# A change to a kernel

A Trainium2 kernel in raw Bass. Each change is traced through the code before it is run; then its result is given, and at the end why.

## The inputs

From the reference program:

~~~python
D_MODEL = 1024
BATCH = 1
SEQ = 256
DEPTH = 2
GRID_W = 64
CTX_LEN = 256
HEAD_DIM = 64
ATTN_HEADS = 8
KV_HEADS = 2
Q_PER_KV = ATTN_HEADS // KV_HEADS
ATTN_WIDTH = ATTN_HEADS * HEAD_DIM
KV_WIDTH = KV_HEADS * HEAD_DIM
WINDOW = 128
BLOCK = 128
FOURIER_GROUPS = 4
FOURIER_GROUP_DIM = 64
FOURIER_WIDTH = FOURIER_GROUPS * FOURIER_GROUP_DIM
CONV_GROUPS = 4
CONV_WIDTH = 256
CONV_TAPS = 3
MIX_WIDTH = ATTN_WIDTH + FOURIER_WIDTH + CONV_WIDTH
PROJ_SIZES = (ATTN_WIDTH, KV_WIDTH, KV_WIDTH, ATTN_WIDTH,
              FOURIER_WIDTH, FOURIER_WIDTH,
              CONV_WIDTH, CONV_WIDTH, CONV_WIDTH, CONV_WIDTH)
PROJ_WIDTH = 2 * ATTN_WIDTH + 2 * KV_WIDTH + 2 * FOURIER_WIDTH + 4 * CONV_WIDTH
ROPE_FREQS = HEAD_DIM // 4
ROPE_BASE = 10000.0
NORM_EPS = 1e-6
N_EVEN = (DEPTH + 1) // 2
N_ODD = DEPTH // 2
N_MOD = 9
D_FF = 2816
EPS = 1e-6
DA_HEADS = 4
DA_HD = 64
DA_VD = 2 * DA_HD
ML_HEADS = 4
ML_QK = 64
ML_V = 128
ML_CONV = 3
GLA_HEADS = 4
GLA_K = 128
CHUNK = 64
def setup_inputs(seed=0):
    out = dict(first_inputs(seed))
    for name, value in second_inputs(seed + 1).items():
        if name != "x":
            out[name + "_2"] = value
    return out
def setup_inputs(seed=0):
    import zlib
    import numpy as np
    out = dict(_drawn_inputs(seed))
    spreads = {}
    factors = {'b_mod': 3.092,
     'sink': 21.561,
     'conv_b': 8.0,
     'mlstm_conv_b_2': 3.831,
     'mlstm_norm_g_2': 3.322}
    for name, (base, spread) in spreads.items():
        noise = np.random.default_rng([zlib.crc32(name.encode()), seed]).standard_normal(out[name].shape)
        drawn = base * np.exp(spread * noise) if base else spread * noise
        out[name] = jnp.asarray(drawn.astype(out[name].dtype))
    for name, factor in factors.items():
        out[name] = (out[name] * factor).astype(out[name].dtype)
    return out
~~~

## The kernel

This version passes the check below. Parts that the changes do not touch are left out, as marked.

~~~python
import math
from contextlib import ExitStack
import numpy as np
import concourse.bass as bass
from concourse import mybir
F32 = mybir.dt.float32
U32 = mybir.dt.uint32
F32R = mybir.dt.float32r
ALU = mybir.AluOpType
ACT = mybir.ActivationFunctionType
AX = mybir.AxisListType
P = 128
# ... lines 13 to 17 left out
TT = NT // P
# ... lines 19 to 98 left out
        self.kind, self.rises, self.kw, self.start = kind, rises, kw, {}
# ... lines 100 to 118 left out
def plan():
# ... lines 120 to 129 left out
    def gemm(w, col0, n, evac, tok=(0, NT), src="h", ks=(KC,), row0=0, fed=True, peel=False, sumsq=None, hper=0, order=tuple(range(KC)), rises=None, **kw):
# ... lines 131 to 138 left out
        add("gemm", r, hper=hper, host=host, order=order, w=w, col0=col0, n=n, evac=evac, tok=tok, src=src, ks=ks,
# ... lines 140 to 156 left out
    add("setup", {"rows_T": 1, "rows_sb": 1, "s_ready": 2})
    add("load", {"tokens_T": KC, "rms_ready": 2, "diag_ready": 2, **{f"bank_free{b}": 1 for b in range(8)}})
    for l in range(DEPTH):
        both = l < DEPTH - 1
        nt = NT if both else SEQ
        if l == 0:
            opening()
            gemm(("w_in", l), 0, 4, "copy", dst=0, hper=2, paired=False)
            gemm(("w_in", l), 512, 4, "copy", dst=4, hper=2)
            gemm(("w_in", l), 1024, 6, "copy", dst=8, hper=4)
            add("gates", {"gates_done": 1}, nt=nt)
            gemm(("w_in", l), 1792, 8, "copy", dst=14, fed=False, hper=4)
            modvec(0, 0, (1,))
            modvec(0, 1, (0,))
        else:
            gemm(("w_in", l), 0, 4, "copy", tok=(0, nt), dst=0, extra="post_c",
                 rises={"rstd_ready": 1, "added": 4, "presq": 3, "pre_added": 2})
            gemm(("w_in", l), 768, 4, "copy", tok=(0, nt), dst=6, extra="sum_c", rises={"presq": 1, "ms_sum": 1, "rms_ready": 1, "diag_ready": 1})
            gemm(("w_in", l), 1280, 4, "copy", tok=(0, nt), dst=10, extra="pre_c", norm=(1, 0), first=0, done=(0, 0, 0),
                 rises={"rstd_ready": 1, "t_ready": 8, "hi_ready": 6, "h_ready": 4})
            add("gates", {"gates_done": 1}, nt=nt)
            gemm(("w_in", l), 1792, 4, "copy", tok=(0, nt), dst=14, extra="pre_c", norm=(1, 0), first=4, done=(8, 6, 4),
                 rises={"hi_ready": 2, "h_ready": 4})
            gemm(("w_in", l), 512, 2, "copy", dst=4)
            gemm(("w_in", l), 2304, 4, "copy", tok=(0, nt), dst=18, fed=False)
# ... lines 182 to 185 left out
        add("mix1", {"v_T": 1, "v_sb": 1, "k_swapped": 1, "roped": 1, "gates_done": 1, "scores_ready": na, "negmax_ready": na,
# ... lines 187 to 189 left out
        if both:
            gemm(("w_out", l), 0, 4, "post", tok=(0, nt), dst=0, l=l, sumsq="y", hper=4, order=OUT_ORDER, clear=True, adds=4,
                 rises={"sq_used": 4, "sums_clear": 1})
            host, hosted = take(4)
            add("cross", {**hosted, "unit_done": 4, "w_hi": 4, "w_ready": 4, "x_done": 4, **{f"bank_free{b}": 2 for b in range(4)}, "sq_ready": 8, "sq_used": 6,
                          "ms_sum": 3, "rms_ready": 3, "diag_ready": 3, "rstd_ready": 2, "added": 4, "presq": 4, "pre_added": 2, **HALF_H}, l=l, host=host)
        else:
            gemm(("w_out", l), 0, 4, "post", tok=(0, nt), dst=0, l=l, sumsq="y", hper=2, order=OUT_ORDER, clear=True, adds=4, extra="sum_ctx2", norm=(2, 0), first=-3, done=(0, 0, 0),
                 rises={"sq_used": 4, "sums_clear": 1, "ms_sum": 1, "rms_ready": 1, "diag_ready": 1, "rstd_ready": 1, "presq": 4, "pre_added": 2, "t_ready": 2})
            gemm(("w_out", l), 512, 4, "post", tok=(0, nt), dst=4, l=l, sumsq="y", order=OUT_ORDER, clear=False, adds=3, extra="pre_ctx2", norm=(2, 0),
                 first=1, done=(2, 0, 0), rises={"sq_used": 3, "t_ready": 6, "hi_ready": 8, "h_ready": 8})
            add("mask", {})
    for l in range(DEPTH):
        last = l == DEPTH - 1
        def seam(tail, start, norm, dst=None, segs=0, latent=False):
# ... lines 205 to 213 left out
            add("seam", r, start=start, norm=norm, dst=dst, segs=segs, host=host, latent=latent, **tail)
        def ffn(i, nt, hpers, after=None):
            w = ("ffn_w_in_2", l, i)
            if (l, i) == (0, 0):
                add("head", {"unit_done": 4, "w_hi": 4, "w_ready": 4, "c_done": 2, **{f"bank_free{b}": 1 for b in range(4)}, "ms_sum": 2, "rms_ready": 2,
                             "diag_ready": 2, "rstd_ready": 2, "added": 4, "presq": 4, "pre_added": 2, **HALF_H,
# ... lines 220 to 222 left out
            for half in range(2):
                if half == 0 and (l, i) != (1, 1):
                    gemm(w, 2 * P, 2 * FH - 4, "swiglu", tok=(0, nt), dst=2, hper=hpers[0])
                    if (l, i) == (0, 0):
                        modvec(1, 0, (0,), (1,))
                else:
                    gemm(w, half * FH * P, 2 * FH, "swiglu", tok=(0, nt), dst=0, hper=hpers[2 * half])
                w_down = dict(w=("ffn_w_out_2", l, i), src="g", ks=(6, 5), row0=half * FH, l=l, g=2 * i)
                if half and after:
                    gemm(w_down.pop("w"), 0, KC - 2, "resid", tok=(0, nt), sumsq="early", **w_down)
                    after(dict(w=("ffn_w_out_2", l, i), **w_down))
                else:
                    gemm(w_down.pop("w"), 0, KC, "resid", tok=(0, nt), sumsq="resid" if half else None,
                         fed=not (last and i and half), peel=i and half, hper=hpers[2 * half + 1], **w_down)
        w = ("even_w_in_2", 0) if l == 0 else ("odd_w_in_2", 0)
        def into_even(tail):
            modvec(1, 0, (1, 2))
            seam(tail, w, (0, 1), dst=0, segs=2)
        def into_last(tail):
            modvec(1, 1, (0, 1, 2))
            seam(tail, ("ffn_w_in_2", 1, 0), (1, 0))
        def into_odd(tail):
            seam(tail, w, (1, 1), dst=0, latent=True)
# ... lines 246 to 249 left out
        if l == 0:
            gemm(w, 512, 4, "copy", dst=4, hper=2)
            add("rotary", {"roped": 1, "lam_e": 1}, half=0)
            gemm(w, 1024, 2, "tok", dst="vda")
            add("rotary", {"roped": 1}, half=1)
            gemm(w, 1536, 4, "copy", dst=8, hper=2)
            add("presplit", {"small_hi": 1, "small_lo": 1, "lam_ready": 1}, l=l)
            gemm(w, 2048, 2, "tok", dst="vm")
            add("rows", {"gate_rows": 1, "gate_bias": 1, "gate_ln": 1, "rows_ready": 1})
            gemm(w, 2560, 4, "copy", dst=12, fed=False, hper=2)
            add("even", {"scores_ready": 32, "negmax_ready": 16, "probs_raw": 32, "probs_ready": 16, "probsT_done": 16, "probsT_sb": 16,
                         "pv_done": 16, "att_evac": 16, "att_sq": 16, "conv_lin": 1, "conv_silu": 1, "ones_set": 1,
# ... lines 262 to 266 left out
            gemm(("even_w_out_2", 0), 0, KC - 2, "resid", sumsq="early", pairs=1, **tail)
            seam(dict(w=("even_w_out_2", 0), **tail), ("ffn_w_in_2", 0, 1), (0, 2), segs=2)
        else:
            add("presplit", {"small_hi": 1, "small_lo": 1}, l=l)
            gemm(w, 512, 2, "copy", dst=4)
            add("decay_gates", {"gate_rows": 1, "lr_sb": 1, "z_done": 8, "gate_bias": 8})
            gemm(w, 768, 2, "copy", dst=6, decays="k", rises={"la_ln": 1})
            gemm(w, 1024, 2, "tok", dst="vtok", dst0=0, decays=0, rises={"la_ln": 1, "decayed": 4})
            gemm(w, 1536, 2, "tok", dst="vtok", dst0=2, decays=1, rises={"decayed": 4})
            gemm(w, 2048, 8, "copy", tok=(0, SEQ), dst=8, fed=False, decays="x", paired=False, ahead=1,
                 rises={"c_exp": 8, "k_exp": 8, "cums": 8, "x_exp": 7, "q_exp": 7, "ckd": 7, "k_in": 7})
            add("odd", {"x_exp": 1, "q_exp": 1, "ckd": 1, "k_in": 1, "ckd_T": 8, "ckd_sb": 8, "st_done": 8, "st_sb": 8, "masked": 1,
# ... lines 279 to 281 left out
            gemm(("odd_w_out_2", 0), 0, 8, "resid", tok=(0, SEQ), l=l, g=1, sumsq="resid")
# ... lines 283 to 291 left out
def build_program(nc, t, const, out):
    phases, total = plan()
    seen = {}
    with ExitStack() as stack:
        def sb(name, shape, dt=F32):
            return stack.enter_context(nc.sbuf_tensor(name, shape, dt))
        sizes = {"resid": KC * NT, "big": 24 * NT, "hT": KC * NT, "mixT": KC * NT, "vtok": TT * D + TT * ML_HEADS, "stage": STAGE * KC * P,
# ... lines 299 to 310 left out
        big3 = big[:, :].rearrange("p (c n) -> p c n", n=NT)
        vtok = over("vtok", "vtok", 0, [P, TT, D])
        vda = over("vda", "vtok", 0, [P, TT, 4, P])
        vm = over("vm", "vtok", TT * 4 * P, [P, TT, 4, P + 1])
        hT = over("hT", "hT", 0, [P, KC, NT])
        mixT = over("mixT", "mixT", 0, [P, KC, NT])
# ... lines 317 to 325 left out
        h_lo = over("h_lo", "mixT", 0, [P, KC, NT], F32R)
# ... lines 327 to 336 left out
        cols2 = sb("cols2", [P, 47])
# ... lines 338 to 348 left out
        presq = work[:, 2048:4096].rearrange("p (s n) -> p s n", n=NT)
# ... lines 350 to 369 left out
        def up(ins, name, times=1, by=1):
            seen[name] = seen.get(name, 0) + times * by
            return ins.then_inc(S(name), by)
# ... lines 373 to 379 left out
        first_late = next(p.at("unit_done") for p in phases if p.kind == "gemm" and p.kw["w"] == ("w_out", 1))
        late = (first_late - 1) % EARLY == 0
        deep_full = [S(f"deep_full{s}") for s in range(DEEP)]
        first_deep = next(p.at("unit_done") for p in phases if p.kind == "seam" and p.at("mod_rows") == total["mod_rows"]) + 4
# ... lines 384 to 395 left out
        CONV_W, CONV_B, MCONV_W, MCONV_B, DIFF_G, ML_G, GLA_G, GLA_B = 0, 12, 16, 28, 32, 33, 37, 39
# ... lines 397 to 403 left out
        def evacuated(eng, p):
            for b in range(8):
                if p.at(f"bank_free{b}"):
                    eng.wait_ge(S(f"bank_free{b}"), p.at(f"bank_free{b}"))
            for name in ("mod_sum", "mod_kept"):
                if p.at(name):
                    eng.wait_ge(S(name), p.at(name))
        def turns(eng, n, step, peel=False):
# ... lines 412 to 465 left out
        def phases_of_first():
            return [(q, j) for q in [q for q in phases if q.kind == "gemm"][:4] for j in range(q.kw["n"])]
# ... lines 468 to 542 left out
        def sp_four(eng, p, w, cols, segments=False):
# ... lines 544 to 647 left out
        def pe_first(eng, p):
            evacuated(eng, p)
# ... lines 650 to 703 left out
        def pe_pre_sums(eng, p, v):
            eng.wait_ge(S("pre_added"), p.at("pre_added", 2))
            pe_half_sums(v, [presq[:, 0, 0:SEQ], presq[:, 0, SEQ:NT]], True, False)
            eng.wait_ge(S("presq"), p.at("presq", 4))
            up(pe_half_sums(v, [presq[:, 3, 0:SEQ], presq[:, 3, SEQ:NT]], False, True), "ms_sum")
# ... lines 709 to 833 left out
        def pe_extra(eng, p, j):
# ... lines 835 to 838 left out
            if what == "sum_c" and j == 2:
                eng.wait_ge(S("added"), p.at("added"))
                eng.wait_ge(S("pre_added"), p.at("pre_added"))
                pe_half_sums(1, [presq[:, 0, 0:SEQ], presq[:, 0, SEQ:NT]], True, False)
                eng.wait_ge(S("presq"), p.at("presq", 1))
                up(pe_half_sums(1, [presq[:, 3, 0:SEQ], presq[:, 3, SEQ:NT]], False, True), "ms_sum")
# ... lines 845 to 957 left out
        def act_first(eng, p):
            for q in range(FIRST // 2):
# ... lines 960 to 963 left out
                for c in (2 * q, 2 * q + 1):
                    for v in range(2):
                        cols = slice(v * SEQ, (v + 1) * SEQ)
                        last = act(mixT[:, c, cols], mixT[:, c, cols], ACT.Identity, bias=modT[0][:, c, v:v + 1], scale=modA[0][:, 0, c, v:v + 1])
                alink(last)
                for c in (2 * q, 2 * q + 1):
                    act_high(p, c, mixT[:, c, :], NT)
# ... lines 971 to 991 left out
        def act_pair_square(eng, p, v, n):
            up(act(presq[:, n, :].rearrange("p (c k) -> p c k", c=2), resid[:, 2 * n:2 * n + 2, v * SEQ:(v + 1) * SEQ], ACT.Square), "presq")
# ... lines 994 to 1130 left out
        def act_split(eng, u, i=0, turn=0, rounds=1):
# ... lines 1132 to 1136 left out
        def act_feed(eng, p, units=range(LEAD)):
# ... lines 1138 to 1213 left out
        def tok_dst(k, i, j, half):
# ... lines 1215 to 1217 left out
            return {"vda": vda, "vm": vm}[k["dst"]][:, tiles, 2 * j:2 * j + 2, 0:P]
# ... lines 1219 to 1259 left out
        def dve_first(eng, p):
            eng.wait_ge(S("rows_T"), 2)
            up(V.tensor_copy(cols2[:, :], ps[:, 4, 0:47]), "rows_sb")
# ... lines 1263 to 1280 left out
            def scaled(*chunks):
                for c in chunks:
                    up(V.tensor_tensor(mixT[:, c, :].rearrange("p (v n) -> p v n", v=2), resid[:, c, :].rearrange("p (v n) -> p v n", v=2),
# ... lines 1284 to 1303 left out
        def dve_modvec(eng, p):
            blk, l = p.kw["block"], p.kw["l"]
            m = 2 * blk + l
            evacuated(eng, p)
# ... lines 1308 to 1377 left out
        def dve_pre_half(eng, p, v, m, n, after_first=None):
# ... lines 1379 to 1546 left out
        def dve_split(eng, u, i=0, turn=0, rounds=1):
            eng.wait_ge(S("w_hi"), i * turn + (u + 1))
            up(V.tensor_tensor(w_lo[:, u % RING], arrival(u)[0], w_hi[:, u % RING].bitcast(F32), ALU.subtract), "w_ready", rounds)
        def dve_feed(eng, p, units=range(LEAD)):
            for s in units:
                dve_split(eng, p.at("unit_done") + s)
        def dve_low(eng, p, n, c, nt):
            eng.wait_ge(S("hi_ready"), p.at("hi_ready", n + 1))
            up(V.tensor_tensor(h_lo[:, c, 0:nt], mixT[:, c, 0:nt], h_hi[:, c, 0:nt].bitcast(F32), ALU.subtract), "h_ready")
# ... lines 1556 to 1632 left out
        def pool_setup(eng, p):
# ... lines 1634 to 1640 left out
        def pool_pairs(eng, p):
            for n in (1, 2):
                eng.wait_ge(S("presq"), p.at("presq", n + 1))
                if n == 2:
                    eng.wait_ge(S("pre_added"), p.at("pre_added", 1))
                up(nc.gpsimd.tensor_tensor(presq[:, 0, :], presq[:, 0, :], presq[:, n, :], ALU.add), "pre_added")
        def pool_cross(eng, p):
# ... lines 1648 to 1654 left out
        def pool_seam(eng, p):
# ... lines 1656 to 1662 left out
        def pool_head(eng, p):
            pool_pairs(eng, p)
        def pool_gemm(eng, p):
# ... lines 1666 to 1688 left out
        G = nc.gpsimd
        def plink(ins):
            chain["pool"] += 1
            ins.then_inc(S("pool_chain"), 1)
            G.wait_ge(S("pool_chain"), chain["pool"])
        def conv3(x, y, taps, w, bias, sets, done=None):
            x, y, tap0, tap2 = (z.rearrange("p (s n) -> p s n", s=sets) for z in (x, y) + taps)
            G.tensor_scalar(y, x, w[1], bias, ALU.mult, ALU.add)
            G.tensor_scalar(tap0, x, w[0], None, ALU.mult)
            plink(G.tensor_scalar(tap2, x, w[2], None, ALU.mult))
            plink(G.tensor_tensor(y[:, :, 1:SEQ], y[:, :, 1:SEQ], tap0[:, :, 0:SEQ - 1], ALU.add))
            ins = G.tensor_tensor(y[:, :, 0:SEQ - 1], y[:, :, 0:SEQ - 1], tap2[:, :, 1:SEQ], ALU.add)
            up(ins, done) if done else plink(ins)
# ... lines 1702 to 1712 left out
        def pe_mix1(eng, p):
# ... lines 1714 to 1716 left out
            evacuated(eng, p)
# ... lines 1718 to 1798 left out
        def act_mix1(eng, p):
            l, sets = p.kw["l"], 2 if p.kw["both"] else 1
            items, nt = items1(p), sets * SEQ
            evacuated(eng, p)
# ... lines 1803 to 1834 left out
            for n in range(len(items)):
# ... lines 1836 to 1843 left out
                if n == HEADS + 3:
                    eng.wait_ge(S("conv_done"), p.at("conv_done", 1))
                    for c in range(4, KC):
                        act_high(p, c, mixT[:, c, 0:nt], nt)
            keep_T(len(items) - 1)
            eng.wait_ge(S("att_T"), p.at("att_T", 4))
            for c in range(4):
                eng.wait_ge(S("att_gated"), p.at("att_gated", c + 1))
                act_high(p, c, mixT[:, c, 0:nt], nt)
# ... lines 1853 to 1859 left out
        def dve_mix1(eng, p):
# ... lines 1861 to 1866 left out
            evacuated(eng, p)
# ... lines 1868 to 1871 left out
            def gate_fourier():
                eng.wait_ge(S("gates_done"), p.at("gates_done"))
                for c in range(2):
                    eng.wait_ge(S("dft3"), p.at("dft3", c + 1))
                    up(V.tensor_tensor(mixT[:, 4 + c, 0:nt], ps[:, 6 + c, 0:nt], big3[:, 12 + c, 0:nt], ALU.mult), "dft3_gated")
            def maxima(n):
                t_, h, k0, kt = items[n]
                eng.wait_ge(S("scores_ready"), p.at("scores_ready", n + 1))
                s_ = ps[:, n % 4, 0:kt * P]
                if t_ < 2:
                    link(V.tensor_tensor_reduce(s_, s_, wmask[t_], 1.0, NEG, ALU.add, ALU.max, nmx[:, n:n + 1]))
                else:
                    link(V.reduce_max(nmx[:, n:n + 1], s_, AX.X))
                up(V.tensor_scalar(nm[:, n:n + 1], nmx[:, n:n + 1], -HD ** -0.5, nsink[:, l * HEADS + h:l * HEADS + h + 1],
                                   ALU.mult, ALU.min), "negmax_ready")
                if h == HEADS - 1:
                    heads = slice(n + 1 - HEADS, n + 1)
                    eng.wait_ge(S("negmax_ready"), p.at("negmax_ready", n + 1))
                    up(V.tensor_tensor(esink[:, heads], nm[:, heads], sinkb[:, l * HEADS:(l + 1) * HEADS], ALU.add), "sink_args")
            def keep(t_):
                heads = slice(t_ * HEADS, (t_ + 1) * HEADS)
                eng.wait_ge(S("sink_exp"), p.at("sink_exp", t_ + 1))
                link(V.tensor_tensor(rsum[:, heads], rsum[:, heads], esink[:, heads], ALU.add))
                link(V.reciprocal(rsum[:, heads], rsum[:, heads]))
                eng.wait_ge(S("pv_done"), p.at("pv_done", HEADS * (t_ + 1)))
                up(V.tensor_tensor(atok1[:, t_, :].rearrange("p (h e) -> p h e", e=HD), ps[:, 6 + t_ % 2, :].rearrange("p (h e) -> p h e", e=HD),
                                   rsum[:, heads].unsqueeze(2).broadcast_to([P, HEADS, HD]), ALU.mult), "att_kept")
            for n in range(len(items)):
                if n == 2:
                    gate_fourier()
                maxima(n)
                if n == HEADS + 2:
                    dve_feed(eng, p, (0, 1))
                if n == HEADS + 6:
                    dve_feed(eng, p, (2,))
                if n == HEADS + 5:
                    for c in range(4, KC):
                        dve_low(eng, p, c - 4, c, nt)
                if n >= HEADS and n % HEADS == 4:
                    keep(n // HEADS - 1)
            keep(len(items) // HEADS - 1)
            for c in range(4):
                eng.wait_ge(S("att_T"), p.at("att_T", c + 1))
                up(V.tensor_tensor(mixT[:, c, 0:nt], ps[:, ATT_BANK[c], 0:nt], big3[:, 6 + c, 0:nt], ALU.mult), "att_gated")
                if c:
                    dve_low(eng, p, 3 + c, c - 1, nt)
            dve_low(eng, p, 7, 3, nt)
        def pool_mix1(eng, p):
            l, sets = p.kw["l"], 2 if p.kw["both"] else 1
            nt = sets * SEQ
            evacuated(eng, p)
            for c in range(2):
                b = big3[:, 16 + c, 0:nt]
                w = [cols2[:, CONV_W + (l * 3 + tap) * 2 + c:CONV_W + (l * 3 + tap) * 2 + c + 1] for tap in range(3)]
                x, y = hT[:, 4 + c, 0:nt], hT[:, 6 + c, 0:nt]
                plink(G.tensor_tensor(x, big3[:, 14 + c, 0:nt], big3[:, 18 + c, 0:nt], ALU.mult))
                conv3(x, y, (tapped[:, 0:nt], mixT[:, 6 + c, 0:nt]), w, cols2[:, CONV_B + 2 * l + c:CONV_B + 2 * l + c + 1], sets)
                plink(G.tensor_tensor(y, y, b, ALU.mult))
            eng.wait_ge(S("gates_done"), p.at("gates_done", 1))
            up(G.tensor_tensor(mixT[:, 6:8, 0:nt], hT[:, 6:8, 0:nt], big3[:, 20:22, 0:nt], ALU.mult), "conv_done")
        probs2 = scr[:, 0:3072].rearrange("p (s k) -> p s k", k=512)
        wT = scr[:, 3072:4096].rearrange("p (s k) -> p s k", k=512)
        rot = big[:, 20 * NT:22 * NT]
        junk = hT[:, 7, 0:P]
        decay = [big[:, 4 * NT:4 * NT + 1280], big[:, 7 * NT:7 * NT + 1280], vtok[:, 0:2, :].rearrange("p a d -> p (a d)")[:, 0:1280],
                 mixT[:, 4:7, :].rearrange("p c n -> p (c n)")[:, 0:1280]]
        dargs = mixT[:, 0:3, :].rearrange("p s (r a q) -> p s r a q", r=2, a=2)
        def decay_parts(j):
            w = decay[j % 4]
# ... lines 1941 to 1947 stand in the diff
        acol, ecol = hT[:, 5, 0:256], hT[:, 6, 0:256]
        ssq = small[:, 168:200]
        dcol = small[:, 200:204]
        items2 = [(h, qt) for h in range(DA_HEADS) for qt in range(TT)]
        N2 = len(items2)
        def keys2(qt):
            return (0, 4) if qt < 2 else (SEQ, 2)
        def narrow(eng, p, out, parts):
            eng.wait_ge(S("small_lo"), p.at("small_lo"))
            x = {"hi": h_hi, "lo": h_lo}
            w = {"hi": parts[0], "lo": parts[1]}
            for k in range(KC):
                for wp, xp in W_X:
                    last = mm(out, w[wp][:, k, :], x[xp][:, k, :], start=k == 0 and wp == xp, stop=k == KC - 1 and wp == "lo")
            return last
        def pe_rows_of_gates(eng, p):
            for name in ("bank_free6", "mod_kept"):
                eng.wait_ge(S(name), p.at(name))
            up(narrow(eng, p, ps[:, 6, :], wgate_p), "gate_rows")
        def pe_scores(eng, p, i):
            h, qt = items2[i]
            k0, kt = keys2(qt)
            if i == 0:
                eng.wait_ge(S("roped"), p.at("roped"))
            if i >= 3:
                eng.wait_ge(S("probs_raw"), p.at("probs_raw", 2 * i - 4))
            for c in range(2):
                if i < 2:
                    eng.wait_ge(S(f"bank_free{2 * i + c}"), p.at(f"bank_free{2 * i + c}"))
                r = slice(64 * c, 64 * c + 64)
                up(mm(ps[:, 2 * (i % 3) + c, 0:kt * P], big3[r, h, qt * P:qt * P + P], big3[r, 4 + h, k0:k0 + kt * P],
                      start=True, stop=True), "scores_ready")
        def pe_even(eng, p):
            def transposes(i):
                kt = keys2(items2[i][1])[1]
                eng.wait_ge(S("probs_ready"), p.at("probs_ready", i + 1))
                if i:
                    eng.wait_ge(S("probsT_sb"), p.at("probsT_sb", i))
                for kb in range(kt):
                    last = tr(ps[:, 6, kb * P:kb * P + P], probs2[:, 2 * (i % 3), kb * P:kb * P + P], ident)
                up(last, "probsT_done")
            def values(i):
                h, qt = items2[i]
                k0, kt = keys2(qt)
                eng.wait_ge(S("probsT_sb"), p.at("probsT_sb", i + 1))
                if i:
                    eng.wait_ge(S("att_evac"), p.at("att_evac", i))
                else:
                    eng.wait_ge(S("ecol_sb"), p.at("ecol_sb", 1))
                for kb in range(kt):
                    last = mm(ps[:, 7, 0:P], wT[:, i % 2, kb * P:kb * P + P], vda[:, k0 // P + kb, h, :], start=kb == 0, stop=kb == kt - 1)
                up(last, "pv_done")
            pe_scores(eng, p, 1)
            eng.wait_ge(S("rows_ready"), p.at("rows_ready"))
            for half, row in enumerate((grow[0], grow[3])):
                for a in range(TT):
                    last = tr(ps[:, 7, half * 256 + a * 64:half * 256 + a * 64 + 64], row[:, a * P:a * P + P], ident[0:64, 0:64])
            up(last, "acol_T")
            evacuated(eng, p)
            for i in range(N2):
                if i + 2 < N2:
                    pe_scores(eng, p, i + 2)
                transposes(i)
                if i:
                    values(i - 1)
            values(N2 - 1)
            eng.wait_ge(S("probs_raw"), p.at("probs_raw", 2 * N2))
            def maxima_row(j):
                h, d = j // 2, j % 2
# ... lines 2017 to 2035 left out
            def memory(j):
# ... lines 2037 to 2041 left out
                else:
                    eng.wait_ge(S("ones_set"), p.at("ones_set", 1))
                for r in range(2):
                    for a in range(2):
# ... lines 2046 to 2050 left out
                        for n, (w, tile) in enumerate(terms):
                            last = mm(ps[:, 5 + r, a * (P + 1):(a + 1) * (P + 1)], w, vm[:, tile, h, :], start=n == 0, stop=n == len(terms) - 1)
# ... lines 2053 to 2088 left out
        def act_even(eng, p):
            evacuated(eng, p)
# ... lines 2091 to 2117 left out
            eng.wait_ge(S("conv_lin"), p.at("conv_lin", 1))
# ... lines 2119 to 2159 left out
            for h in range(ML_HEADS):
                eng.wait_ge(S("mem_gated"), p.at("mem_gated", h + 1))
                act_high(p, 4 + h, mixT[:, 4 + h, :], NT)
        def dve_rotary(eng, p):
            eng.wait_ge(S("smalls_in"), 16 * SMALLS)
            half = p.kw["half"]
            evacuated(eng, p)
# ... lines 2167 to 2207 left out
        def dve_head_start(eng, p):
            eng.wait_ge(S("lam_ready"), p.at("lam_ready"))
            link(V.scalar_tensor_tensor(small[:, 164:165], small[:, 163:164], -LAM_INIT, small[:, 162:163], ALU.add, ALU.subtract))
            link(V.tensor_scalar(small[:, 165:166], cols2[:, DIFF_G:DIFF_G + 1], 1.0 - LAM_INIT, None, ALU.mult))
            dve_maxima(eng, p, 0)
            dve_combine(eng, p, 0)
        def dve_even(eng, p):
            evacuated(eng, p)
# ... lines 2216 to 2225 left out
                    keep(i - 2)
            keep(N2 - 2)
            keep(N2 - 1)
            def args(j):
                eng.wait_ge(S("bcast"), p.at("bcast", j + 1))
                if j >= 3:
                    eng.wait_ge(S("decay"), p.at("decay", j - 2))
                up(V.scalar_tensor_tensor(dargs[:, j % 3].rearrange("p r a q -> p (r a) q"), ps[:, ROW_BANK[j % 3], :].rearrange("p (b q) -> p b q", q=P), -1.0,
                                          mmask[:, j % 2, 0, 0:P].unsqueeze(1).broadcast_to([P, TT, P]), ALU.mult, ALU.add), "args")
            def weighted(j):
                eng.wait_ge(S("decay"), p.at("decay", j + 1))
                eng.wait_ge(S("qk_done"), p.at("qk_done", j // 2 + 1))
                diagonal, full, across = decay_parts(j)
                qk = ps[:, 0:2, :].rearrange("p r (b q) -> p r b q", q=P)
                V.tensor_tensor(diagonal, diagonal, qk[:, :, 0::3, :], ALU.mult)
                V.tensor_tensor(full, full, qk[:, :, 1 + j % 2, :], ALU.mult)
                up(V.tensor_tensor(across, across, ps[:, 2, :].rearrange("p (s q) -> p s q", s=2), ALU.mult), "weighted")
            def memory(j):
                h, d = j // 2, j % 2
                eng.wait_ge(S("numden"), p.at("numden", j + 1))
                nd = ps[:, 5:7, 0:2 * (P + 1)].rearrange("p b (t n) -> p b t n", n=P + 1)
                den, dc = nd[:, :, :, P], dcol.rearrange("p (b t) -> p b t", b=2)
                if j == 0:
                    eng.wait_ge(S("ecol_sb"), p.at("ecol_sb", 1))
                floor = ecol.rearrange("p (b t r) -> p b t r", b=2, r=64)[:, :, :, 32 * d + h]
                link(V.scalar_tensor_tensor(dc, floor, HD ** 0.5, den, ALU.mult, ALU.max))
                link(V.scalar_tensor_tensor(dc, den, -1.0, dc, ALU.mult, ALU.max))
                link(V.reciprocal(dcol, dcol))
                if d == 0:
                    up(V.tensor_tensor(mtok[:, :, h, :].rearrange("p (b t) e -> p b t e", b=2), nd[:, :, :, 0:P],
                                       dc.unsqueeze(3).broadcast_to([P, 2, 2, P]), ALU.mult), "mem_done")
                else:
                    eng.wait_ge(S("mem_done"), p.at("mem_done", j))
                    for t_ in range(TT):
                        m = mtok[:, t_, h, :]
                        last = V.scalar_tensor_tensor(m, nd[:, t_ // 2, t_ % 2, 0:P], dcol[:, t_:t_ + 1], m, ALU.mult, ALU.add)
                    up(last, "mem_done")
            eng.wait_ge(S("smalls_in"), 16 * SMALLS)
            for j in range(3):
                args(j)
            for j in range(8):
                weighted(j)
                if j:
                    memory(j - 1)
                if j + 3 < 8:
                    args(j + 3)
                if j == 2:
                    dve_feed(eng, p, (0, 1))
                if j == 5:
                    dve_feed(eng, p, (2,))
            eng.wait_ge(S("roots"), p.at("roots", 1))
            up(V.reciprocal(ssq[:, 0:16], ssq[:, 0:16]), "rstds")
            memory(7)
            eng.wait_ge(S("roots"), p.at("roots", 2))
            up(V.reciprocal(ssq[:, 16:32], ssq[:, 16:32]), "rstds")
            eng.wait_ge(S("rstds"), p.at("rstds", 2))
            rs = ssq[:, 16:32].rearrange("p (t h) -> p t h", h=4)
            for h in range(ML_HEADS):
                m = mtok[:, :, h, :]
                up(V.tensor_tensor(m, m, rs[:, :, h].unsqueeze(2).broadcast_to([P, TT, P]), ALU.mult), "mem_normed")
            for h in range(DA_HEADS):
                eng.wait_ge(S("hi_ready"), p.at("hi_ready", h + 1))
                up(V.scalar_tensor_tensor(h_lo[:, h, :], ps[:, h, :], small[:, 165:166], h_hi[:, h, :].bitcast(F32), ALU.mult, ALU.subtract), "h_ready")
            eng.wait_ge(S("osig"), p.at("osig", 1))
            for h in range(ML_HEADS):
                eng.wait_ge(S("mem_T"), p.at("mem_T", h + 1))
                up(V.scalar_tensor_tensor(mixT[:, 4 + h, :], ps[:, 4 + h, :], cols2[:, ML_G + h:ML_G + h + 1], big3[:, 12 + h, :], ALU.mult, ALU.mult),
                   "mem_gated")
# ... lines 2294 to 2306 stand in the diff
        lrT = diag[0:64, :]
        ckd = big3[:, 16:24, SEQ:NT]
        ckdT = scr[:, 3072:5120].rearrange("p (i n) -> p i n", n=SEQ)
        state = big3[:, 16:24, SEQ:NT]
        amask = big3[:, 8:16, SEQ:NT]
        otok = big[:, 16 * NT:20 * NT].rearrange("p (a h e) -> p a h e", a=2, h=GLA_HEADS)
        softplus = [big3[:, 8:16, SEQ:NT], big3[:, 8:16, 0:SEQ]]
        def gates_of(d):
            return big3[:, 16 + 4 * d:20 + 4 * d, :].rearrange("p c (s n) -> p (c s) n", s=2)
        bend, blast, eblast = small[:, 0:8], small[:, 32:64], small[:, 64:96]
        STREAMS = [(d, h) for d in range(2) for h in range(GLA_HEADS)]
        def pe_decay_gates(eng, p):
            eng.wait_ge(S("smalls_in"), 16 * SMALLS)
            for name in ("bank_free4", "bank_free5", "bank_free6", "bank_free7", "mod_sum", "mod_kept"):
                eng.wait_ge(S(name), p.at(name))
            up(narrow(eng, p, ps[0:64, 4, :], wlr_p), "gate_rows")
            eng.wait_ge(S("lr_sb"), p.at("lr_sb", 1))
            for i, (d, h) in enumerate(STREAMS):
                if i >= 4:
                    eng.wait_ge(S("gate_bias"), p.at("gate_bias", i - 3))
                r = slice(32 * d, 32 * d + 16)
                up(mm(ps[:, 4 + i % 4, :], wgla[r, h * P:h * P + P], lrT[r, :], start=True, stop=True), "z_done")
        def pe_odd(eng, p):
            evacuated(eng, p)
            for i, (d, h) in enumerate(STREAMS):
                eng.wait_ge(S("ckd"), p.at("ckd", i - 6))
                if i >= 4:
                    eng.wait_ge(S("ckd_sb"), p.at("ckd_sb", i - 3))
                for a in range(2):
                    last = tr(ps[:, i % 4, a * P:a * P + P], ckd[:, i, a * P:a * P + P], ident)
                up(last, "ckd_T")
            for i, (d, h) in enumerate(STREAMS):
                eng.wait_ge(S("ckd_sb"), p.at("ckd_sb", i + 1))
                if i >= 4:
                    eng.wait_ge(S("st_sb"), p.at("st_sb", i - 3))
                for a in range(2):
                    last = mm(ps[:, 4 + i % 4, 0:SEQ], ckdT[:, i, a * P:a * P + P], vtok[:, 2 + a, h * SEQ:h * SEQ + SEQ], start=a == 0, stop=a == 1)
                up(last, "st_done")
            for i, (d, h) in enumerate(STREAMS):
                eng.wait_ge(S("x_in"), p.at("x_in", i + 1))
                eng.wait_ge(S("xkd_sb"), p.at("xkd_sb", i - 3)) if i >= 4 else eng.wait_ge(S("ckd_sb"), p.at("ckd_sb", 8))
                for a in range(2):
                    last = tr(ps[:, i % 4, a * P:a * P + P], hT[:, i, SEQ + a * P:SEQ + a * P + P], ident)
                up(last, "xkd_T")
                eng.wait_ge(S("q_in"), p.at("q_in", i + 1))
                eng.wait_ge(S("weighted"), p.at("weighted", i - 3)) if i >= 4 else eng.wait_ge(S("st_sb"), p.at("st_sb", 8))
                for a in range(2):
                    last = mm(ps[:, 4 + i % 4, a * P:a * P + P], mixT[:, i, SEQ + a * P:SEQ + a * P + P], mixT[:, i, a * P:a * P + P],
                              start=True, stop=True)
                up(last, "qk_done")
            eng.wait_ge(S("xkd_sb"), p.at("xkd_sb", 8))
            eng.wait_ge(S("weighted"), p.at("weighted", 8))
            for i, (d, h) in enumerate(STREAMS):
                for a in range(2):
                    mm(ps[:, h, a * SEQ:a * SEQ + SEQ], amask[:, i, a * P:a * P + P], vtok[:, a, h * SEQ:h * SEQ + SEQ],
                       start=d + a == 0, stop=False, skip_group_check=True)
            def rows_of(d, st):
                c = 3 - st if d else st
                return c, slice(64 * (c % 2), 64 * (c % 2) + 64), c // 2
            for st in range(4):
                for h in range(GLA_HEADS):
                    m = 4 * st + h
                    if st:
                        eng.wait_ge(S("u_sb"), p.at("u_sb", 2 * (m - 4) + 2))
                    for d in range(2):
                        c, r, a = rows_of(d, st)
                        last = mm(ps[r, h, a * SEQ:a * SEQ + SEQ], mixT[:, 4 * d + h, c * CHUNK:c * CHUNK + CHUNK], state[:, 4 * d + h, :],
                                  start=False, stop=True, skip_group_check=True)
                        if st == 3:
# ... lines 2376 to 2407 left out
        def act_stream(eng, p, i):
# ... lines 2409 to 2412 left out
            up(act(mixT[:, i, SEQ:NT], big3[:, 16 + i, 0:SEQ], ACT.Exp, scale=-1.0 / GLA_TAU), "k_exp")
# ... lines 2414 to 2416 left out
        def act_odd(eng, p):
            evacuated(eng, p)
# ... lines 2419 to 2438 left out
            for c in range(KC):
                eng.wait_ge(S("mem_gated"), p.at("mem_gated", c + 1))
                act_high(p, c, mixT[:, c, 0:SEQ], SEQ)
        def dve_decay_gates(eng, p):
            for i in range(8):
                eng.wait_ge(S("z_done"), p.at("z_done", i + 1))
                up(V.tensor_scalar(big3[:, 16 + i, :], ps[:, 4 + i % 4, :], cols2[:, GLA_B + i:GLA_B + i + 1], None, ALU.add), "gate_bias")
# ... lines 2446 to 2457 left out
                ends = bx.rearrange("p (c k) -> p c k", k=CHUNK)[:, :, 0 if d else CHUNK - 1]
                V.tensor_scalar(blast[:, 4 * i:4 * i + 4], ends, 1.0 / GLA_TAU, None, ALU.mult)
                up(V.tensor_scalar(bend[:, i:i + 1], end, 1.0 / GLA_TAU, None, ALU.mult), "decayed")
        def dve_keys(eng, p, i, ready):
            h = i % 4
            eng.wait_ge(S("c_exp"), p.at("c_exp", ready))
            up(V.tensor_tensor(ckd[:, i, :], ckd[:, i, :], big3[:, 4 + h, SEQ:NT], ALU.mult), "ckd")
            eng.wait_ge(S("k_exp"), p.at("k_exp", ready))
            up(V.tensor_tensor(mixT[:, i, SEQ:NT], big3[:, 4 + h, 0:SEQ], mixT[:, i, SEQ:NT], ALU.mult), "k_in")
        def dve_stream(eng, p, i):
            if i == 0:
                eng.wait_ge(S("decayed"), p.at("decayed"))
                eng.wait_ge(S("unit_done"), p.at("unit_done"))
            bx = big3[:, 16 + i, 0:SEQ]
            up(V.scalar_tensor_tensor(hT[:, i, SEQ:NT].rearrange("p (c k) -> p c k", k=CHUNK), bx.rearrange("p (c k) -> p c k", k=CHUNK),
                                      -1.0 / GLA_TAU, blast[:, 4 * i:4 * i + 4].unsqueeze(2).broadcast_to([P, 4, CHUNK]),
                                      ALU.mult, ALU.add), "cums")
            if i:
                dve_keys(eng, p, i - 1, i)
        def dve_odd(eng, p):
            evacuated(eng, p)
            dve_keys(eng, p, 7, 0)
            def queries(i):
                h = i % 4
                eng.wait_ge(S("x_exp"), p.at("x_exp", i - 6))
                up(V.tensor_tensor(hT[:, i, SEQ:NT], big3[:, 4 + h, 0:SEQ], hT[:, i, SEQ:NT], ALU.mult), "x_in")
                eng.wait_ge(S("q_exp"), p.at("q_exp", i - 6))
                up(V.scalar_tensor_tensor(mixT[:, i, 0:SEQ], big3[:, h, 0:SEQ], P ** -0.5, big3[:, 16 + i, 0:SEQ], ALU.mult, ALU.mult), "q_in")
            queries(0)
            queries(1)
            for i in range(8):
                eng.wait_ge(S("st_done"), p.at("st_done", i + 1))
                up(V.tensor_copy(state[:, i, :], ps[:, 4 + i % 4, 0:SEQ]), "st_sb")
                if i + 2 < 8:
                    queries(i + 2)
            eng.wait_ge(S("masked"), p.at("masked", 1))
            for i, (d, h) in enumerate(STREAMS):
                eng.wait_ge(S("qk_done"), p.at("qk_done", i + 1))
                up(V.copy_predicated(amask[:, i, :].rearrange("p (a q) -> p a q", a=2),
                                     gmask[:, d, :].bitcast(U32).unsqueeze(1).broadcast_to([P, 2, P]),
                                     ps[:, 4 + i % 4, 0:SEQ].rearrange("p (a q) -> p a q", a=2)), "weighted")
            dve_feed(eng, p)
            eng.wait_ge(S("e_exp"), p.at("e_exp", 1))
            for st in range(3):
                for h in range(GLA_HEADS):
                    eng.wait_ge(S("u_done"), p.at("u_done", 2 * (4 * st + h) + 2))
                    for d in range(2):
                        i, c = 4 * d + h, 3 - st if d else st
                        up(V.scalar_tensor_tensor(state[:, i, :], state[:, i, :], eblast[:, 4 * i + c:4 * i + c + 1], ps[:, 4 + 2 * (h % 2) + d, 0:SEQ],
                                                  ALU.mult, ALU.add), "u_sb")
            eng.wait_ge(S("roots"), p.at("roots", 1))
            link(V.reciprocal(ssq[:, 0:8], ssq[:, 0:8]))
            for h in range(GLA_HEADS):
                up(V.tensor_tensor(otok[:, :, h, :], ps[:, h, :].rearrange("p (a e) -> p a e", a=2),
                                   ssq[:, 2 * h:2 * h + 2].unsqueeze(2).broadcast_to([P, 2, SEQ]), ALU.mult), "mem_normed")
            eng.wait_ge(S("osig"), p.at("osig", 1))
            for c in range(KC):
                eng.wait_ge(S("mem_T"), p.at("mem_T", c // 2 + 1))
                up(V.scalar_tensor_tensor(mixT[:, c, 0:SEQ], ps[:, 4 + c // 2, c % 2 * SEQ:c % 2 * SEQ + SEQ], cols2[:, GLA_G + c % 2:GLA_G + c % 2 + 1],
                                          big3[:, 8 + c, 0:SEQ], ALU.mult, ALU.mult), "mem_gated")
                if c:
                    dve_low(eng, p, c - 1, c - 1, SEQ)
            dve_low(eng, p, KC - 1, KC - 1, SEQ)
        def pool_odd(eng, p):
            evacuated(eng, p)
            up(G.memset(amask, 0.0), "masked")
        def run(eng, stages):
            for p in phases:
                if p.kind in stages:
# ... lines 2527 to 2533 stand in the diff
        @block.tensor
        def _(eng):
            run(eng, {"setup": pe_setup, "cross": pe_cross, "head": pe_head, "seam": pe_seam, "load": pe_load, "first": pe_first, "norm": pe_norm, "gemm": pe_gemm,
                      "mix1": pe_mix1, "rows": pe_rows_of_gates, "decay_gates": pe_decay_gates, "even": pe_even, "odd": pe_odd, "store": pe_store})
        @block.scalar
        def _(eng):
            run(eng, {"setup": act_setup, "cross": act_cross, "head": act_head, "seam": act_seam, "load": act_load, "first": act_first, "presplit": act_presplit, "gates": act_gates, "rows": act_rows_of_gates, "decay_gates": act_decay_gates, "norm": act_norm, "gemm": act_gemm,
                      "mix1": act_mix1, "even": act_even, "odd": act_odd, "store": act_store})
        @block.vector
        def _(eng):
            run(eng, {"setup": dve_setup, "cross": dve_cross, "head": dve_head, "seam": dve_seam, "load": dve_load, "first": dve_first, "presplit": dve_presplit, "rotary": dve_rotary, "rows": dve_rows_of_gates, "decay_gates": dve_decay_gates, "modvec": dve_modvec, "norm": dve_norm,
                      "gemm": dve_gemm, "mix1": dve_mix1, "even": dve_even, "odd": dve_odd, "store": dve_store})
    for name, n in total.items():
        assert seen.get(name, 0) == n, (name, seen.get(name, 0), n)
INPUTS = ["x", "c", "ctx", "c_ctx", "w_mod", "b_mod", "g_pre", "g_post", "w_in", "w_out", "sink", "w_fourier", "conv_w",
          "conv_b", "c_2", "ctx_2", "c_ctx_2", "ada_w_2", "ada_b_2", "norm_g_2", "ffn_w_in_2", "ffn_w_out_2",
          "even_w_in_2", "even_w_out_2", "diff_lambda_2", "diff_norm_g_2", "mlstm_conv_w_2", "mlstm_conv_b_2",
          "mlstm_gate_b_2", "mlstm_norm_g_2", "odd_w_in_2", "odd_w_out_2", "gla_w_gate_2", "gla_b_gate_2",
          "gla_norm_g_2", "final_g_2"]
def dram_views(ap):
    v = dict(ap)
    for n in ("x", "ctx", "ctx_2"):
        v[n] = ap[n][0]
    for n in ("c", "c_2"):
        v[n] = ap[n][0].rearrange("(r p) -> r p", p=P)
    for n in ("c_ctx", "c_ctx_2", "final_g_2"):
        v[n] = ap[n].rearrange("(r p) -> r p", p=P)
    for n in ("g_pre", "g_post", "conv_b", "mlstm_conv_b_2", "diff_norm_g_2", "gla_norm_g_2"):
        v[n] = ap[n].rearrange("l (r p) -> (l r) p", p=P)
    for n in ("norm_g_2", "conv_w", "mlstm_conv_w_2"):
        v[n] = ap[n].rearrange("l s (r p) -> (l s r) p", p=P)
    v["mlstm_norm_g_2"] = ap["mlstm_norm_g_2"][0]
    v["gla_b_gate_2"] = ap["gla_b_gate_2"][0].rearrange("d (r p) -> (d r) p", p=P)
    v["gla_w_gate_2"] = ap["gla_w_gate_2"][0]
    v["sink"] = ap["sink"].rearrange("l h -> (l h)")
    v["diff_lambda_2"] = ap["diff_lambda_2"][0].rearrange("a b -> (a b)")
    v["mlstm_gate_b_2"] = ap["mlstm_gate_b_2"][0].rearrange("a (b o) -> (a b) o", o=1)
    wf = ap["w_fourier"].rearrange("l (c g) p n -> g p (l c) n", g=2)
    v["w_fourier"] = [wf[0], wf[1]]
    return v
def kernel(**inputs):
    import concourse.bacc as bacc
    from concourse.bass_utils import run_bass_kernel_spmd
    nc = bacc.Bacc("TRN2", target_bir_lowering=False, num_devices=1)
    arrays, aps = {}, {}
    for name in INPUTS:
        a = np.ascontiguousarray(inputs[name])
        arrays[f"in_{name}"] = a
        aps[name] = nc.dram_tensor(f"in_{name}", a.shape, mybir.dt.from_np(a.dtype), kind="ExternalInput").ap()
    arrays["in_const"] = np.ascontiguousarray(np.concatenate(list(CONST.values()), axis=1))
    const = nc.dram_tensor("in_const", (P, CONST_W), F32, kind="ExternalInput").ap()
    out = nc.dram_tensor("out_0", (1, SEQ, D), F32, kind="ExternalOutput").ap()
    build_program(nc, dram_views(aps), const, out[0])
    result = run_bass_kernel_spmd(nc, [arrays], core_ids=[0])
    return result.results[0]["out_0"]
~~~

## The check

Each version is built for the chip and then run in the instruction-level simulator with its race detector on. The run must end, and the outputs must be finite and agree with the reference within bounds. A version can fail by a data race, a semaphore race, a deadlock, NaN or inf, wrong values, a read of memory that it has not written, or a refusal by the build. The simulator fills memory that was never written with NaN and refuses most reads of bytes that still belong to an earlier tile.

## Change 1, to the kernel above

~~~diff
--- before.py
+++ after.py
@@ -1941,7 +1941,6 @@
             return (w[:, 0:512].rearrange("p (r a q) -> p r a q", r=2, a=2), w[:, 512:768].rearrange("p (r q) -> p r q", r=2),
                     w[:, 768:1280].rearrange("p (s q) -> p s q", s=2))
         ROW_BANK = (3, 4, 7)
-        convt = mixT[:, 6:8, :]
         atok = hT[:, 0:4, :].rearrange("p t (h e) -> p t h e", h=4)
         mtok = big3[:, 0:4, :].rearrange("p t (h e) -> p t h e", h=4)
         grow = [big3[0:64, 20 + i, :] for i in range(4)]
@@ -2294,13 +2293,17 @@
                 if h:
                     dve_low(eng, p, 3 + h, 3 + h, NT)
             dve_low(eng, p, 7, 7, NT)
+        def pool_presplit(eng, p):
+            if p.kw["l"]:
+                return
+            evacuated(eng, p)
+            for c in range(4):
+                w = [cols2[:, MCONV_W + tap * 4 + c:MCONV_W + tap * 4 + c + 1] for tap in range(3)]
+                conv3(big3[:, 8 + c, :], big3[:, 16 + c, :], tuple(big3[:, n, :] for n in ((17, 18), (18, 19), (19, 8), (8, 9))[c]), w, cols2[:, MCONV_B + c:MCONV_B + c + 1], 2,
+                      "conv_lin" if c == 3 else None)
         def pool_even(eng, p):
             evacuated(eng, p)
             up(G.memset(vm[:, :, :, P:P + 1], 1.0), "ones_set")
-            for c in range(4):
-                w = [cols2[:, MCONV_W + tap * 4 + c:MCONV_W + tap * 4 + c + 1] for tap in range(3)]
-                conv3(big3[:, 8 + c, :], big3[:, 16 + c, :], (convt[:, 0, :], convt[:, 1, :]), w, cols2[:, MCONV_B + c:MCONV_B + c + 1], 2,
-                      "conv_lin" if c == 3 else None)
             eng.wait_ge(S("rstds"), p.at("rstds", 1))
             rs = ssq[:, 0:16].rearrange("p (t h) -> p t h", h=4)
             up(G.tensor_tensor(atok, atok, rs.unsqueeze(3).broadcast_to([P, TT, 4, P]), ALU.mult), "att_normed")
@@ -2527,7 +2530,7 @@
                     stages[p.kind](eng, p)
         @block.gpsimd
         def _(eng):
-            run(eng, {"cross": pool_cross, "head": pool_head, "seam": pool_seam, "setup": pool_setup, "gemm": pool_gemm, "mix1": pool_mix1, "even": pool_even, "odd": pool_odd})
+            run(eng, {"cross": pool_cross, "head": pool_head, "seam": pool_seam, "setup": pool_setup, "gemm": pool_gemm, "mix1": pool_mix1, "presplit": pool_presplit, "even": pool_even, "odd": pool_odd})
         @block.sync
         def _(eng):
             run(eng, {"setup": sp_setup, "mask": sp_mask, "cross": sp_cross, "head": sp_head, "seam": sp_seam, "mix1": sp_mix1, "gemm": sp_gemm, "store": sp_store})
~~~

### Trace

1. The diff, in order.
 - Hunk 1 deletes `convt = mixT[:, 6:8, :]`.
 - Hunk 2 adds `pool_presplit`, which does nothing for l = 1. For l = 0 it calls `evacuated` and runs four `conv3` calls with x = big3 8..11, y = big3 16..19 and taps in big3 17, 18, 19, 8, 9.
 - Hunk 2 also removes the same four calls from `pool_even`.
 - Hunk 3 registers the stage on the Pool queue. No plan entry, PSUM bank or shape changes.

2. Could a printed line still use `convt`? Its only printed use is the removed call. The replacements are `[P, NT]` slices of big3, fp32 in SBUF, legal for GpSimd. `z.rearrange("p (s n) -> p s n", s=sets)` takes x, y and both taps at one shape.

3. Is x written before the read? `gemm(w, 1536, 4, "copy", dst=8, hper=2)` fills big3 8..11 and precedes `presplit` in the plan. `evacuated` waits for every `bank_free{b}` at `p.at(...)`, the count of all earlier phases. That includes this gemm's evacuations, assuming those raise `bank_free` as `evacuated` implies; the evacuation lines are left out.

4. Trips, for c = 0, 1, 2, 3.
 - c=0: x 8, y 16, taps 17 and 18.
 - c=1: x 9, y 17, taps 18 and 19. The old contents of 17 and 18 were read by c=0's two adds, both followed by a `plink` wait.
 - c=2: x 10, y 18, taps 19 and 8. Slot 8 was x of c=0, finished; 18 and 19 were taps of c=1, finished.
 - c=3: x 11, y 19, taps 8 and 9. Slot 8 was read by c=2's final add, and that add is plinked since `done` is None.
 No trip overwrites an earlier y (16, 17, 18) or a later x (10, 11).

5. Are the cross-trip waits real? `plink` raises `pool_chain` and Pool waits for the new value. Within a trip the first two `tensor_scalar` writes share a partition layout with the adds. The Trainium skill's GPSIMD page warns about reading partitions another core wrote in the preceding instruction; here each partition stays with its core, and the reading adds follow the plinked tap2.

6. Does the temporary's move matter? `h_lo = over("h_lo", "mixT", 0, ...)` covers all of mixT. At `presplit` h_lo is still needed by `narrow` and the gemms at columns 2048 and 2560. The old taps at mixT 6:8 would have destroyed it; the new ones do not touch it.

7. Do other engines write 8..11 or 16..19 between `presplit` and `even`? The gemm at 2048 goes to `vm` in vtok. The gemm at 2560 goes to big3 12..15. `grow` is big3 20..23 and `rot` is 20..21. None meet the new range. Scratch in `dve_rows_of_gates`, `act_rows_of_gates` and the presplit functions stands in left-out lines, as does the place of `wgate_p`.

8. Earlier users of 16..19: FFN data could have lived in big. Its consumers are PE reads whose results were evacuated many phases earlier, and those counts lie below the ones awaited in step 3. Pool has no wait on `roped` itself, and rotary's printed scratch starts at 20.

9. Semaphore totals: `conv_lin` still rises once, at c == 3. `act_even` waits `p.at("conv_lin", 1)` with `p` the even phase, where the rise is declared, so the value is 1. An early increment meets that wait unchanged, and the end assertion sees 1. A later `bank_free` rise needs the bank refilled after its former evacuation, so no different increment can satisfy Pool's wait in its place.

10. Deadlock? Pool waits only on evacuations of phases ahead of `presplit`; its own work for those phases is already queued in front. Later `pool_gemm` work is delayed by the convolution but nothing in the convolution waits for it. At l = 1 the stage returns at once.

11. `pool_even` keeps `evacuated` and the ones memset; `ones_set` is still raised before `rstds`. The last conv add and the memset touch big3 and vtok, so their missing link is harmless. Convolution taps in cols2 come from `rows_sb` in the first phase, and `pool_mix1` reads the same tile long before.

12. The riskiest access is the early write of big3 16..19 and reuse of 8 and 9. The ordering by `evacuated` and `plink` closes the printed hazards; only unseen scratch in the row-gate phases remains. The forecast is a pass.

Verdict before the run: it passes the check (chance of passing: 75 in 100).

### Result

The version passed the check.

## Why change 1 passed

A near version failed with a data race:

~~~text
RaceCondition: Single-core race (core 0)
WRITE(vm_53) without proper synchronization with prior op READ(vtok_51) which is Pool instruction #77, but this WRITE is only synchronized with Pool instructions through #73.
Prior Instruction I-277 :  PL TensorTensor wait:S[pool_chain]>=21 out=[dt.float32@big_50_set+8193:[[12288, 128], [256, 2], [1, 255]]] in=[dt.float32@big_50_set+8193:[[12288, 128], [256, 2], [1, 255]], dt.float32@vtok_51_set+2048:[[4096, 128], [256, 2], [1, 255]]] op=AluOpType.add  update:S[pool_chain]++1
[cut]
~~~

From that version to this one:

~~~diff
--- before.py
+++ after.py
@@ -1942,5 +1942,4 @@
                     w[:, 768:1280].rearrange("p (s q) -> p s q", s=2))
         ROW_BANK = (3, 4, 7)
-        convt = presq[:, 0:2, :]
         atok = hT[:, 0:4, :].rearrange("p t (h e) -> p t h e", h=4)
         mtok = big3[:, 0:4, :].rearrange("p t (h e) -> p t h e", h=4)
@@ -2301,5 +2300,5 @@
             for c in range(4):
                 w = [cols2[:, MCONV_W + tap * 4 + c:MCONV_W + tap * 4 + c + 1] for tap in range(3)]
-                conv3(big3[:, 8 + c, :], big3[:, 16 + c, :], (convt[:, 0, :], convt[:, 1, :]), w, cols2[:, MCONV_B + c:MCONV_B + c + 1], 2,
+                conv3(big3[:, 8 + c, :], big3[:, 16 + c, :], tuple(big3[:, n, :] for n in ((17, 18), (18, 19), (19, 8), (8, 9))[c]), w, cols2[:, MCONV_B + c:MCONV_B + c + 1], 2,
                       "conv_lin" if c == 3 else None)
         def pool_even(eng, p):
~~~

The change moves the convolution ahead of the vm and column-2560 projections, so its temporaries must avoid everything those projections read or write. That is where it could most easily break. The line that keeps it right is `tuple(big3[:, n, :] for n in ((17, 18), (18, 19), (19, 8), (8, 9))[c])`: every temporary is an output slot not yet started or an input slot already consumed, and the `plink` waits separate the trips. The later gemms write `vm` and big3 12..15. Their operand `h_lo`, which overlies mixT, stays untouched.

The near version took its taps from `presq[:, 0:2, :]`. Its message shows the first add reading `vtok_51` at +2048 while updating big3 slot 16 (+8193), that is `tap0` of c = 0. `vm` is laid over the same buffer from `TT * 4 * P` = 2048. The write of `vm_53` was ordered only through Pool instruction #73, and the read is #77. The writer is cut from the message; it is likely the evacuation of `gemm(w, 2048, 2, "tok", dst="vm")`, which the printed code never makes wait for the convolution. With taps in big3 that overlap is gone.

The deciding rule, that a write needs synchronization with a prior read of the same bytes, comes from the message.

On a chip. No chip run of this version is shown, and a pass in the simulator leaves that open.

The trace in hindsight. The forecast was right. Steps 4, 6 and 7 decide it: the slot rotation, the preserved `h_lo`, and later projections landing in `vm` and big3 12..15.

Step 10 is false where it says "Pool waits only on evacuations": `evacuated` also waits on `mod_sum` and `mod_kept` when their counts are nonzero, and `plink` waits on `pool_chain`. No deadlock follows, as the run shows.

Step 3 rested on left-out evacuation lines, step 7 on left-out row-gate and presplit scratch, and step 8 on a guess about earlier users of big. The pass settles those doubts for the simulator.

To carry over. When work moves ahead of other phases, check each scratch slice, through every name laid over its buffer, against what those phases read and write, and against the waits of the later writers.
